# A change to a kernel

A Trainium2 kernel in Tile. Each change is traced through the code before it is run; then its result is given, and at the end why.

## The inputs

From the reference program:

~~~python
D_MODEL = 2048
BATCH = 1
SEQ = 512
DEPTH = 1
CHUNK = 64
N_META = 16
Q_BLOCK = 128
EPS = 1e-6
NEG_BIG = -1e30
MLA_HEADS = 8
Q_LORA = 512
KV_LORA = 512
NOPE_DIM = 128
ROPE_DIM = 64
V_DIM = 128
ROPE_THETA = 10000.0
SB_HEADS = 8
SB_HEAD_DIM = 128
A_WIDTH = MLA_HEADS * V_DIM
B_WIDTH = SB_HEADS * SB_HEAD_DIM
IN_SPLITS = (Q_LORA, KV_LORA, ROPE_DIM, B_WIDTH, B_WIDTH, B_WIDTH, D_MODEL, D_MODEL)
IN_COLS = sum(IN_SPLITS)
PEER_HEADS = 8
PEER_NKEYS = 128
PEER_N_EXPERTS = PEER_NKEYS * PEER_NKEYS
PEER_TOPK = 16
PEER_QDIM = 256
PEER_HALF = PEER_QDIM // 2
PEER_BLOCK = 128
kernel_name = "hybrid_mla_stickbreaking_peer_block"
_drawn_inputs = setup_inputs
def setup_inputs(seed: int = 0) -> dict:
    key = jax.random.key(seed)
    ks = jax.random.split(key, 20)
    f32 = jnp.float32
    def nrm(k, shape, scale):
        return jax.random.normal(k, shape, f32) * scale
    def gain(k, shape):
        return 1.0 + 0.05 * jax.random.normal(k, shape, f32)
    offsets = jax.random.randint(ks[1], (BATCH, 1), 0, 64) * CHUNK
    positions = (offsets + jnp.arange(SEQ, dtype=jnp.int32)[None, :]).astype(jnp.int32)
    return {
        "x": nrm(ks[0], (BATCH, SEQ, D_MODEL), 1.0),
        "positions": positions,
        "meta_tokens": nrm(ks[2], (N_META, D_MODEL), 1.0),
        "norm_mix_g": gain(ks[3], (DEPTH, D_MODEL)),
        "w_in": nrm(ks[4], (DEPTH, D_MODEL, IN_COLS), D_MODEL ** -0.5),
        "mla_q_norm_g": gain(ks[5], (DEPTH, Q_LORA)),
        "mla_w_uq": nrm(ks[6], (DEPTH, Q_LORA, MLA_HEADS * (NOPE_DIM + ROPE_DIM)), Q_LORA ** -0.5),
        "mla_kv_norm_g": gain(ks[7], (DEPTH, KV_LORA)),
        "mla_w_uk": nrm(ks[8], (DEPTH, KV_LORA, MLA_HEADS * NOPE_DIM), KV_LORA ** -0.5),
        "mla_w_uv": nrm(ks[9], (DEPTH, KV_LORA, MLA_HEADS * V_DIM), KV_LORA ** -0.5),
        "w_branch_a": nrm(ks[10], (DEPTH, A_WIDTH, D_MODEL), A_WIDTH ** -0.5),
        "w_branch_b": nrm(ks[11], (DEPTH, B_WIDTH, D_MODEL), B_WIDTH ** -0.5),
        "w_out": nrm(ks[12], (DEPTH, D_MODEL, D_MODEL), D_MODEL ** -0.5),
        "norm_ffn_g": gain(ks[13], (DEPTH, D_MODEL)),
        "peer_w_q": nrm(ks[14], (DEPTH, D_MODEL, PEER_HEADS * PEER_QDIM), D_MODEL ** -0.5),
        "peer_sub_keys": nrm(ks[15], (DEPTH, PEER_HEADS, 2, PEER_NKEYS, PEER_HALF), PEER_HALF ** -0.5),
        "peer_u": nrm(ks[16], (DEPTH, PEER_N_EXPERTS, D_MODEL), D_MODEL ** -0.5),
        "peer_v": nrm(ks[17], (DEPTH, PEER_N_EXPERTS, D_MODEL), 0.2),
        "final_norm_g": gain(ks[18], (D_MODEL,)),
    }
def setup_inputs(seed=0):
    import zlib
    import numpy as np
    out = dict(_drawn_inputs(seed))
    spreads = {}
    factors = {'mla_q_norm_g': 8.0, 'mla_kv_norm_g': 7.213, 'norm_ffn_g': 8.0}
    for name, (base, spread) in spreads.items():
        noise = np.random.default_rng([zlib.crc32(name.encode()), seed]).standard_normal(out[name].shape)
        drawn = base * np.exp(spread * noise) if base else spread * noise
        out[name] = __import__('jax').numpy.asarray(drawn.astype(out[name].dtype))
    for name, factor in factors.items():
        out[name] = (out[name] * factor).astype(out[name].dtype)
    return out
~~~

## The kernel

This version passes the check below. Parts that the changes do not touch are left out, as marked.

~~~python
import math
from contextlib import ExitStack
import numpy as np
import concourse.bass as bass
import concourse.tile as tile
from concourse import mybir
F32 = mybir.dt.float32
F32R = mybir.dt.float32r
BF16 = mybir.dt.bfloat16
F16 = mybir.dt.float16
I32 = mybir.dt.int32
U32 = mybir.dt.uint32
# ... lines 13 to 15 left out
PSUM = bass.MemoryType.PSUM
DRAM = bass.MemoryType.DRAM
NOSYNC = mybir.DependencyInfo(mybir.DependencyClass.NoSync, mybir.DependencyReason.DATA)
SYNC = mybir.DependencyInfo(mybir.DependencyClass.Sync, mybir.DependencyReason.DATA)
P = 128
D = 2048
KC = D // P
SEQ = 512
META = 16
LEN = SEQ + META
XW = 576
EPS = 1e-6
NEG = -1e30
H = 8
QL = 512
ROPE = 64
NK = 128
# ... lines 33 to 47 stand in the diff
STAY = (6, 7)
STEPS = [[(g, q) for q in ((0, 1, 2) if i % 2 == 0 else (3, 4, 5)) for g in (i - 1, i) if 0 <= g < NG] +
         [(i, q) for q in STAY if i < NG] for i in range(NG + 1)]
BLOCKS = [b for step in STEPS for b in step]
assert len(set(BLOCKS)) == len(BLOCKS) == 8 * NG
IN_SPLITS = (512, 512, 64, 1024, 1024, 1024, D, D)
OFFS = np.cumsum((0,) + IN_SPLITS)
CONST = {}
MIXER_CONST = ("perm", "freq", "sign", "halfpi")
EARLY_CONST = ("tri", "neg")
def _constants():
    p = np.arange(P)
    cols = {
# ... lines 61 to 67 left out
        "iota": np.arange(TOPK)[None, :] * np.ones((P, 1)),
        "first": np.where(np.arange(TOPK) < 4, 16 * np.arange(TOPK), 48 + 4 * np.arange(TOPK))[None, :] * np.ones((P, 1)),
# ... lines 70 to 74 left out
    for part in range(3):
        arrs, o = [], 0
        for k, v in cols.items():
            if part == (1 if k in MIXER_CONST else 2 if k in EARLY_CONST else 0):
                v = np.asarray(v, np.float64).astype(np.float32)
                CONST[k] = (part, o, o + v.shape[1])
                o += v.shape[1]
                arrs.append(v)
        out.append(np.ascontiguousarray(np.concatenate(arrs, axis=1)))
# ... lines 84 to 89 left out
SELECT = np.concatenate([np.arange(P)[:, None] * n // P == np.arange(n)[None, :] for n in NS[1:]], axis=1).astype(np.float32)
# ... lines 91 to 114 left out
def _layout(x, positions, meta_tokens, norm_mix_g, w_in, mla_q_norm_g, mla_w_uq, mla_kv_norm_g,
# ... lines 116 to 120 left out
    sub, u, v = f(peer_sub_keys)[0], f(peer_u)[0], f(peer_v)[0]
# ... lines 122 to 124 left out
    def half(w, hf):
# ... lines 126 to 161 left out
    for i, n in enumerate(FRONT):
        front[i] = tile_of(*n)
    ut = u.reshape(NK, NK, 2, 8, P).transpose(0, 2, 4, 3, 1).reshape(NK * 2, P, 1024)
    vb = v.reshape(NG, GRP, P, 8, 256).transpose(0, 3, 2, 1, 4).reshape(NG, 8, P, 1024)
    vb = np.stack([vb[b] for b in BLOCKS])
    xt = np.concatenate([f(meta_tokens), f(x)[0]], axis=0).T.reshape(KC, P, LEN)
    pos = np.concatenate([np.arange(META, dtype=np.int32), f(positions)[0].astype(np.int32)])
    gains = np.concatenate([f(g).reshape(-1, P).T for g in
                            (norm_mix_g, mla_q_norm_g, mla_kv_norm_g, norm_ffn_g, final_norm_g)], axis=1)
    c = np.ascontiguousarray
    return {"front": front, "ut": c(ut), "vb": c(vb), "u": c(u), "v": c(v), "xt": c(xt),
            "pos": c(pos[None]), "gains": c(gains), "mla_mask": MLA_MASK, "select": SELECT, "const": CONST_ARR[0], "const_m": CONST_ARR[1], "const_e": CONST_ARR[2],
            "iota": c(np.broadcast_to(np.arange(P, dtype=np.float32), (P, P)))}
def _two_pi_pieces(scale):
    out, rest = [], 2.0 * math.pi * scale
    for _ in range(4):
# ... lines 178 to 188 left out
def body(tc, nc, a, dbg=None):
    V, S, T, G, SP = nc.vector, nc.scalar, nc.tensor, nc.gpsimd, nc.sync
    top = ExitStack()
    cp = top.enter_context(tc.tile_pool(name="const", bufs=1, side="left"))
    wp = top.enter_context(tc.tile_pool(name="weights", bufs=3, side="left"))
    pp = top.enter_context(tc.tile_pool(name="psum", bufs=8, space=PSUM))
    dp = top.enter_context(tc.tile_pool(name="dram", bufs=1, space=DRAM))
    def ps_tile(name="ps"):
        return pp.tile([P, 512], F32, name=name, tag="ps")
    more = {"n": 0, "pool": None, "tails": None}
    def raw_half():
        return wp.tile([P, 1024], F32, name="wr", tag="wr", bufs=4)
    def wtile(src, eng=None, parts=False):
        more["n"] += 1
        raw = raw_half()
        if more["tails"] is not None and more["n"] % 5 in (1, 3):
            hi, lo = more["tails"][more["n"] % 5 // 2]
        else:
            w_ = more["pool"] if more["pool"] is not None and more["n"] % 4 == 0 else wp
            hi = w_.tile([P, 1024], F32R, name="wh", tag="wh")
            lo = w_.tile([P, 1024], F32R, name="wl", tag="wl")
        def load(s):
# ... lines 211 to 217 stand in the diff
        return hi, lo
    def front(name, m=0, hf=0, eng=None, parts=False):
        return wtile(a["front"][FIDX[(name, m, hf)]], eng, parts)
    def mm3(ps, wh, wl, xh, xl, start, stop):
        T.matmul(ps, wl, xh, start=start, stop=False)
        T.matmul(ps, wh, xl, start=False, stop=False)
        T.matmul(ps, wh, xh, start=False, stop=stop)
    def split(hi, lo, src, eng=None):
        S.activation(hi, src, AF.Copy)
        (eng or V).tensor_sub(lo, src, hi.bitcast(F32))
    def dump(name, ap):
        if dbg is not None and name in dbg:
            SP.dma_start(dbg[name], ap)
    def ln_exp(after=None):
        ins = S.preload_act_table_set("natural_log_exp_and_others")
        if after is not None:
            tc.add_manual_dep(ins.ins, after.ins.name, NOSYNC, reason="after the last function of another set")
# ... lines 235 to 243 left out
    gates = dp.tile([2, KC, P, SEQ], F32, name="gates")
    ht_d = dp.tile([KC, P, SEQ], F32, name="ht_d")
    gwb_d = dp.tile([NB, P], F32, name="gwb_d")
    eob_d = dp.tile([NB, P], I32, name="eob_d")
    xn_d = dp.tile([NB, D], F32, name="xn_d")
    h_d = dp.tile([NG, P, GRP, ND], F32, name="h_d")
    g_d = dp.tile([NG, P, NBT, GRP, TH], F32, name="g_d")
    def rstd(out, ssq, n, dim, pool, tags=("rs_v", "rs_r", "rs_t"), bufs=None):
        w = n // (2 if n > 512 else 1)
        for c0 in range(0, n, w):
            ps = ps_tile()
            T.matmul(ps[:, :w], ones, ssq[:, c0:c0 + w], start=True, stop=True)
            if tags is None:
# ... lines 257 to 262 left out
            S.activation(t, ps[:, :w], AF.Ln, scale=1.0 / dim, bias=C("eps"))
            V.tensor_scalar(v, ps[:, :w], 1.0 / dim, EPS, ALU.mult, ALU.add)
            S.activation(r0, t, AF.Exp, scale=-0.5)
# ... lines 266 to 280 left out
    lw = low.enter_context(tc.tile_pool(name="low", bufs=1, side="left", reuse_waits="tile"))
# ... lines 282 to 291 left out
    QC = [(META, SEQ)]
# ... lines 293 to 305 left out
    with tc.tile_pool(name="load", bufs=3, side="right") as lp:
        nil = lp.tile([P, SEQ], BF16, name="nil", bufs=1)
        G.memset(nil, 0.0)
        ps = ps_tile()
        for _ in range(9):
# ... lines 311 to 333 left out
        third = proj("cq", 2, QC)
        for c, raw in enumerate(raws):
            sq = S.activation(ssx if c == 0 else raw, raw, AF.Square)
            tc.add_manual_dep(sq.ins, more["xh"].ins.name, NOSYNC, reason="after the parts")
            if c:
                add = V.tensor_add(ssx, ssx, raw)
                tc.add_manual_dep(add.ins, more["xl"].ins.name, NOSYNC, reason="after the parts")
# ... lines 341 to 344 left out
    ap_ = stage.enter_context(tc.tile_pool(name="sba", bufs=1, side="right"))
# ... lines 346 to 350 left out
    def evac(dst, pss, cols):
        for ps, (c0, n) in zip(pss, cols):
            o = c0 - cols[0][0]
            ins = V.tensor_mul(dst[:, o:o + n], ps[:, :n], rx[:, c0:c0 + n])
# ... lines 355 to 407 left out
        for t0, n in ((0, 4), (4, 1)):
# ... lines 409 to 434 left out
        S.activation(ex, ex, AF.Ln, bias=ones[:, :1])
# ... lines 436 to 470 left out
        ps = ps_tile()
# ... lines 472 to 480 left out
    def gate(n):
        for _ in range(n):
            m, gi = gate_todo.pop(0)
            gt = ap_.tile([P, SEQ], F32, name="gt")
            ev = evac(gt, proj(("ga", "gb")[gi], m, QC), QC)
# ... lines 486 to 511 left out
        ln_exp(S.activation(cos_t, k0, AF.Sin, scale=-1.0, bias=C("halfpi")))
# ... lines 513 to 542 left out
    yp = yap.enter_context(tc.tile_pool(name="ya", bufs=1, side="right", reuse_waits="tile"))
# ... lines 544 to 547 left out
    lp = stage.enter_context(tc.tile_pool(name="mla", bufs=1, side="right", reuse_waits="tile"))
# ... lines 549 to 554 left out
    for hi, lo, raw in ((cqh, cql, cqs), (ckh, ckl, ckvs)):
# ... lines 556 to 573 left out
    lq = stage.enter_context(tc.tile_pool(name="rotary", bufs=1, side="left", reuse_waits="tile"))
# ... lines 575 to 632 left out
        (ps,) = lora(qk["w"][0], hj, cqh, cql, [(0, SEQ)])
        split(qnh, qnl, ps)
        yield
        for ps, (c0, n) in zip(lora(qk["w"][1], hj, ckh, ckl, KCOLS), KCOLS):
# ... lines 637 to 639 left out
    def mla_s(h):
# ... lines 641 to 644 left out
        for i in range(4):
# ... lines 646 to 664 left out
            for pi, (c0, n) in enumerate(parts):
                S.activation(pt[:, o + c0:o + c0 + n], pss[pi][:, :n], AF.Exp, bias=nb, scale=at_scale,
                             accum_out=sm[:, pi:pi + 1])
# ... lines 668 to 677 left out
        py = ps_tile()
# ... lines 679 to 712 left out
    for h in range(H):
# ... lines 714 to 719 left out
        run(*([mla_s(h + 1)] if h + 1 < H else []), *([mla_p(h + 2)] if h + 2 < H else []), mla_y(h))
    stage.close()
    hgs = ExitStack()
    stage = ExitStack()
    sp2 = stage.enter_context(tc.tile_pool(name="branch", bufs=1, side="right"))
    ys = [(yah, yal)]
    for n, y in (("b", yb),):
        yh_ = sp2.tile([P, H, SEQ], F32R, name=f"yh_{n}")
        yl_ = sp2.tile([P, H, SEQ], F32R, name=f"yl_{n}")
        for h in range(H):
            split(yh_[:, h], yl_[:, h], y[:, h])
        ys.append((yh_, yl_))
    mixer.close()
    merge = ExitStack()
    bp = merge.enter_context(tc.tile_pool(name="merge", bufs=1, side="left"))
    mgh = bp.tile([P, KC, SEQ], F32R, name="mgh")
    mgl = bp.tile([P, KC, SEQ], F32R, name="mgl")
    for m in range(KC):
        acc = []
        for name, yh_, yl_, gi in (("wa", *ys[0], 0), ("wb", *ys[1], 1)):
            gt = sp2.tile([P, SEQ], F32, name="g2", bufs=4)
            SP.dma_start(gt, gates[gi, m])
            wh, wl = front(name, m)
            ps = ps_tile()
            for k in range(8):
                s = slice(k * P, (k + 1) * P)
                mm3(ps, wh[:, s], wl[:, s], yh_[:, k], yl_[:, k], k == 0, k == 7)
            sg = S.activation(gt, gt, AF.Sigmoid)
            V.tensor_mul(gt, gt, ps)
            acc.append(gt)
        G.tensor_add(acc[0], acc[0], acc[1])
        split(mgh[:, m], mgl[:, m], acc[0])
    ln_exp(sg)
    stage.close()
    yap.close()
    xp_ = top.enter_context(tc.tile_pool(name="natural", bufs=1, side="right"))
    xg = xp_.tile([P, D], F32, name="xg")
    xgb = xp_.tile([P, D], F32, name="xgb")
    hgp = hgs.enter_context(tc.tile_pool(name="hg", bufs=1, side="right"))
    hgh = hgp.tile([P, KC, SEQ], F32R, name="hgh")
    hgl = hgp.tile([P, KC, SEQ], F32R, name="hgl")
# ... lines 761 to 767 stand in the diff
            pt_ = ps_tile()
            for j, (x_, w) in enumerate(((xg, P), (xgb, NB))):
                T.transpose(pt_[:w, j * P:(j + 1) * P], gr[:, j, :w], ident)
                S.activation(x_[:w, m * P:(m + 1) * P], pt_[:w, j * P:(j + 1) * P], AF.Copy)
        for m in range(KC):
            xr = op.tile([P, SEQ], F32, name="xr", bufs=3)
            SP.dma_start(xr, a["xt"][m][:, META:])
            ps = ps_tile()
            for hf in range(2):
                wh, wl = front("wo", m, hf)
                for k in range(8):
                    s = slice(k * P, (k + 1) * P)
                    kk = hf * 8 + k
                    mm3(ps, wh[:, s], wl[:, s], mgh[:, kk], mgl[:, kk], kk == 0, kk == KC - 1)
            V.tensor_add(xr, xr, ps)
            S.dma_start(ht_d[m], xr)
            gm = gain("ffn")[:, m:m + 1]
            if m == KC - 1:
                sq = op.tile([P, SEQ], F32, name="hsq")
                S.activation(sq, xr, AF.Square)
                V.tensor_add(rh_, rh_, sq)
            S.activation(hgh[:, m], xr, AF.Copy, scale=gm)
            V.scalar_tensor_tensor(hgl[:, m], xr, gm, hgh[:, m].bitcast(F32), ALU.mult, ALU.subtract)
            if m < KC - 1:
                sq = rh_ if m == 0 else op.tile([P, SEQ], F32, name="hsq")
                G.tensor_mul(sq, xr, xr)
                if m:
                    G.tensor_add(rh_, rh_, sq)
            gr = op.tile([P, 2, P], F32, name="gr") if m < KC - 1 else gr_last
            V.tensor_scalar(gr[:, 0], xr[:, TA:], gm, None, ALU.mult)
            V.tensor_scalar(gr[:, 1, :NB], xr[:, ND:TA], gm, None, ALU.mult)
            late.append((m, gr))
            if m:
                natural(*late.pop(0))
    last_natural = late.pop(0)
    merge.close()
    if dbg is not None and "h1" in dbg:
        SP.dma_start(dbg["h1"], ht_d)
    rt = ExitStack()
    rp = rt.enter_context(tc.tile_pool(name="routes", bufs=1, side="left"))
    act = rp.tile([P, P], F32, name="act")
    gw_all = rp.tile([P, 4, P], F32, name="gw_all")
    eo = rp.tile([P, P], I32, name="eo")
    actb = rp.tile([P, NB], F32, name="actb")
    gwb = rp.tile([P, NB], F32, name="gwb")
    eob = rp.tile([P, NB], I32, name="eob")
    stage = ExitStack()
    rk = stage.enter_context(tc.tile_pool(name="rank", bufs=1, side="right"))
    lists = rk.tile([P, D], F32, name="lists")
    v1, i1 = (lists[:, c * D // 2:(c + 1) * D // 2].rearrange("p (t h k) -> p t h k", t=4, h=16) for c in range(2))
    i1 = i1.bitcast(U32)
    def top16(vals, idx, src, n):
        wk = rk.tile([P, NK], F32, name="wk")[:, :n]
        V.max(vals[:, :8], src)
        V.max_index(idx[:, :8], vals[:, :8], src)
        V.match_replace(wk, vals[:, :8], src, -3.0e38)
        V.max(vals[:, 8:], wk)
        V.max_index(idx[:, 8:], vals[:, 8:], wk)
    iota = C("iota")
    sh2 = [P, H, TOPK]
# ... lines 828 to 836 stand in the diff
        shp = [P, 2, TOPK, TOPK]
        tv = pool.tile([P, H, TOPK], F32, name="tv", bufs=1)
        ef = keys[ti] = pool.tile([P, 2, H, TOPK], F32, name="ef", bufs=1)
        for h0 in range(0, H, n):
            hs = slice(2 * h0, 2 * (h0 + n))
            vv, ii = (t[:, ti, hs].rearrange("p (h c) k -> p h c k", c=2) for t in (v1, i1))
            i1f = pool.tile([P, 4, 2, TOPK], F32, name="i1f", bufs=1)[:, :n]
            V.tensor_copy(i1f, ii)
            cand = pool.tile([P, 512], F32, name="cand", bufs=1)[:, :n * 112].rearrange("p (h x) -> p h x", x=112)
            for x0, a0, na, nb in ((0, 0, 4, 16), (64, 4, 12, 4)):
                V.tensor_tensor(cand[:, :, x0:x0 + na * nb].rearrange("p h (a b) -> p h a b", b=nb),
                                vv[:, :, 0, a0:a0 + na, None].to_broadcast([P, n, na, nb]),
                                vv[:, :, 1, None, :nb].to_broadcast([P, n, na, nb]), ALU.add)
            step = pool.tile([P, 4, TOPK], F32, name="step", bufs=1)[:, :n]
            V.tensor_copy(step[:, :, :1], i1f[:, :, 0, :1])
            V.tensor_sub(step[:, :, 1:], i1f[:, :, 0, 1:], i1f[:, :, 0, :TOPK - 1])
            yield
            tp = pool.tile([P, 4, TOPK], U32, name="tp", bufs=1)[:, :n]
            for h in range(n):
                top16(tv[:, h0 + h], tp[:, h], cand[:, h], 112)
                yield
            pf, pb = (pool.tile([P, 4, TOPK], F32, name=x, bufs=1)[:, :n] for x in ("pf", "pb"))
            tmp = pool.tile([P, 512], F32, name="tmp", tag="cand", bufs=1)[:, :2 * n * TOPK]
            tmp = tmp.rearrange("p (c h k) -> p c h k", c=2, k=TOPK)
# ... lines 861 to 866 left out
            V.scalar_tensor_tensor(p12, pf, 64.0, p12, ALU.is_ge, ALU.mult)
            V.tensor_sub(pb, pb, p12)
            yield
            for c, (place, table, op_) in enumerate(((pf, C("first"), ALU.is_ge), (pb, iota, ALU.is_equal))):
                for h in range(0, n, 2):
                    oh = pool.tile([P, 512], F32, name="oh", tag="cand", bufs=1).rearrange("p (h k a) -> p h k a", h=2, k=TOPK)
                    key = step[:, h:h + 2] if c == 0 else i1f[:, h:h + 2, 1]
                    V.tensor_tensor(oh, place[:, h:h + 2, :, None].to_broadcast(shp), table[:, None, None, :].to_broadcast(shp), op_)
                    yield
# ... lines 876 to 887 stand in the diff
        sm = pool.tile([P, H], F32, name="gsum", bufs=1)
        V.reduce_sum(sm, gw, axis=AX.X)
# ... lines 890 to 900 stand in the diff
            wh, wl = wtile(a["ut"][2 * e + hf])
            for kc in range(8):
                s = slice(kc * P, (kc + 1) * P)
                kk = hf * 8 + kc
# ... lines 905 to 912 stand in the diff
            G.dma_start(t, ht_d[len(raws)][:, :ND])
            raws.append(t)
        sk = {}
        def scores(hc, qh, ql):
            ps = ps_tile()
            skh, skl = sk["now"]
            s = slice(hc % 8 * P, (hc % 8 + 1) * P)
            for ti in range(4):
                t = slice(ti * P, (ti + 1) * P)
                mm3(ps[:, t], qh[:, t], ql[:, t], skh[:, s], skl[:, s], True, True)
            sc = sp_.tile([P, 4, NK], F32, name="sc")
            S.activation(sc, ps.rearrange("p (t n) -> p t n", n=NK), AF.Copy)
            for ti in (3, 2, 0, 1):
                top16(v1[:, ti, hc], i1[:, ti, hc], sc[:, ti], NK)
            if hc % 4 == 3:
                for _ in range(10):
                    next(early, None)
        late = []
        wq = {(0, hf): front("wq", 0, hf, G if hf else V) for hf in range(2)}
        for _ in range(KC):
            raw_in()
        for hc in range(16):
            ps = ps_tile()
            for hf in range(2):
                wh, wl = wq.pop((hc, hf)) if (hc, hf) in wq else front("wq", hc, hf, G if hf else V)
                for k in range(8):
                    s = slice(k * P, (k + 1) * P)
                    kk = hf * 8 + k
                    mm3(ps, wh[:, s], wl[:, s], hgh[:, kk], hgl[:, kk], kk == 0, kk == KC - 1)
                    if (hc, kk) == (0, 3):
                        rstd(rh_, rh_, SEQ, D, sp_, ("qf", "sc", "sc"))
            qh = sp_.tile([P, SEQ], F32R, name="pqh")
            ql = sp_.tile([P, SEQ], F32R, name="pql")
            qf = sp_.tile([P, SEQ], F32, name="qf")
            if hc == 0:
                for hf in range(2):
                    wq[1, hf] = front("wq", 1, hf)
                for m in range(KC):
                    V.scalar_tensor_tensor(raws[m], raws[m], gain("ffn")[:, m:m + 1], rh_[:, :ND], ALU.mult, ALU.mult)
# ... lines 952 to 957 stand in the diff
                S.dma_start(xn_d, xgb[:NB])
            split(qh, ql, qf)
            late.append((hc, qh, ql))
            if hc == 1:
                V.memset(rh_[:, :ND], 1.0)
            if hc == 4:
# ... lines 964 to 979 stand in the diff
                skl = sp_.tile([P, 1024], F32R, name="skl", bufs=1)
# ... lines 981 to 992 stand in the diff
    SP.dma_start(iota_f, a["iota"])
    iota_b = gr_last[:, 0].bitcast(F16).rearrange("p (k t) -> p k t", t=2)
    S.activation(iota_b, iota_f[:, :, None].to_broadcast([P, P, 2]), AF.Copy)
    keys_b = gr_last[:, 1].bitcast(F16).rearrange("p (c t) -> p c t", c=2)
    more_oh = up.tile([P, 2, 2, P, 2], F16, name="more_oh", bufs=1)
# ... lines 998 to 1004 stand in the diff
    def gates_of(ti):
        ef = keys[ti]
        ps = ps_tile()
        for j, src in enumerate((ef[:, 0].rearrange("p h k -> p (h k)"), ef[:, 1].rearrange("p h k -> p (h k)"),
                                 gw_all[:, ti])):
            T.transpose(ps[:, j * P:(j + 1) * P], src, ident)
        S.activation(keys_b, ps[:, :2 * P].rearrange("p (c t) -> p c t", c=2), AF.Copy)
        w, rest = ps[:, 2 * P:3 * P], ps[:, 3 * P:]
        V.tensor_scalar(piece, w, GW, None, ALU.mult)
        wt = gw_all[:, ti], wt_low
        V.tensor_copy(wt[0], piece)
        V.scalar_tensor_tensor(rest, w, GW, wt[0], ALU.mult, ALU.subtract)
# ... lines 1017 to 1019 left out
        n = min(P, ND - ti * P)
        m = n // 2
        for p in range(m + 5):
            q0 = p - 4
            if q0 >= 0 and q0 % 2 == 0 and q0 < m:
                bank = ps_tile()
                for q in range(q0, min(q0 + 2, m)):
                    for t in range(2):
                        o = ((q - q0) * 2 + t) * P
                        for c in (1, 0):
                            T.matmul(bank[:, o:o + P], ohs[q % 4][:, 1, :, t], wos[:, q % 4, c, :, t],
                                     start=c == 1, stop=c == 0)
                banks.append((bank, ti * P + 2 * q0, min(4, n - 2 * q0)))
            if p < m:
                V.tensor_tensor(ohs[p % 4], keys_b[:, :, None, 2 * p:2 * p + 2].to_broadcast([P, 2, P, 2]),
                                iota_b[:, None].to_broadcast([P, 2, P, 2]), ALU.is_equal)
            yield
            gate_out()
            if p < m:
                for t in range(2):
                    for c in range(2):
# ... lines 1041 to 1047 stand in the diff
                return
            ps, tok, w = banks.pop(0)
# ... lines 1050 to 1060 stand in the diff
    def routing():
        for ti in (2, 0, 1):
            yield from route(ti, 4, rk)
            routed.append(ti)
            while routed:
                yield
    def gating():
        for _ in range(NT):
            while not routed:
                yield
            g_ = gates_of(routed[0])
            next(g_)
            routed.pop()
            yield
            yield from g_
        while banks:
            gate_out(1)
            yield
        gs["gated"] = True
# ... lines 1080 to 1142 stand in the diff
    held = {}
    def group_in(g):
        if g not in held:
            ht = hin_tile()
            SP.dma_start(ht, h_d[g])
            held[g] = [ht, group_g(g)]
# ... lines 1149 to 1156 stand in the diff
            row_step(more["lo"], 7 if gs["six"] is not None and gs["six"] + 5 <= n < OWN - 7 else 5 if n < OWN - 5 else 3)
    more["tails"] = [(Tail(hgh, k), Tail(hgl, k)) for k in (0, 8)]
    for e in range(NK):
        g = e // GRP
        if e == NK // 2:
            spread_rows()
        if e == NK - 4:
            assert next(steps, steps) is steps and next(gate_steps, steps) is steps
            assert gs["done"] >= OWN
            group_in(0)
        def beside(hf):
            next(gate_steps, None)
            if hf == 0:
# ... lines 1170 to 1177 stand in the diff
                beside(hf)
        else:
            ps = u_products(e, beside)
        hb = up.tile([P, ND], F32, name="hb")
        more["gelu"] = S.activation(hb, ps[:, :ND], AF.Gelu)
        S.dma_start(h_d[g][:, e % GRP], hb)
        if e == NK - 2:
            gated(*held[0])
            parts = {0: [vi.tile([P, D], F32R, name=x, tag=t)[:, :GRP * ND].rearrange("p (j t) -> p j t", t=ND)
                         for x, t in (("vah", "gin"), ("val", "hin"))]}
            split(*parts[0], held.pop(0)[0])
        if e == NK - 1:
            group_in(1)
        rows_due(e + 0.5)
    assert gs["done"] == NU
    more["tails"] = None
    stage.close()
    hgs.close()
    fin = ExitStack()
    ap2 = fin.enter_context(tc.tile_pool(name="acc", bufs=1, side="right", reuse_waits="tile"))
    vp = fin.enter_context(tc.tile_pool(name="vp", bufs=2, side="left", reuse_waits="tile"))
    more["pool"] = fin.enter_context(tc.tile_pool(name="weights_v", bufs=1, side="left", reuse_waits="tile"))
# ... lines 1200 to 1205 stand in the diff
        for c0 in range(0, KC, 8):
            ps = ps_tile()
            for c in range(8):
                T.matmul(ps[:, c * n:(c + 1) * n], y(c0 + c), sel, start=True, stop=True)
            V.tensor_add(acc[:, c0:c0 + 8, cols], acc[:, c0:c0 + 8, cols],
                         ps[:, :8 * n].rearrange("p (c t) -> p c t", t=n))
    def group_split(g):
        parts[g] = [vp.tile([P, GRP, ND], F32R, name=x, bufs=3) for x in ("vah", "val")]
        split(*parts[g], held.pop(g)[0])
    n = 0
    gs["pool"] = vp
    ssf = ap2.tile([P, SEQ], F32, name="ssf")
    rf = ap2.tile([P, SEQ], F32, name="rf")
    def fin_add(c, t0, t1, first):
        t = slice(t0, t1)
        sq = ssf if first else vp.tile([P, SEQ], F32, name="fsq", bufs=1)
        S.activation(sq[:, t], acc[:, c, t], AF.Square)
        if not first:
            V.tensor_add(ssf[:, t], ssf[:, t], sq[:, t])
    def fin_out(t0, t1):
        sc = vp.tile([P, D], F32, name="sc", tag="row", bufs=1).rearrange("p (k t) -> p k t", t=SEQ)
        rstd(rf[:, t0:t1], ssf[:, t0:t1], t1 - t0, D, [sc[:, k] for k in range(3)], None)
        for c0, n in ((0, 1), (1, 2), (3, 3), (6, 3), (9, 3), (12, 2), (14, 1), (15, 1)):
            for c in range(c0, c0 + n):
                V.scalar_tensor_tensor(acc[:, c, t0:t1], acc[:, c, t0:t1], gain("fin")[:, c:c + 1],
                                       rf[:, t0:t1], ALU.mult, ALU.mult)
            SP.dma_start(a["out"][c0:c0 + n, :, t0:t1].rearrange("k p t -> p k t"), acc[:, c0:c0 + n, t0:t1])
    banks_of, begun, done = {}, {STAY[0] * 2 + c for c in range(4)}, []
    def residual(c, dst, t):
        ld = S.dma_start(dst, ht_d[c][:, t])
        tc.add_manual_dep(ld.ins, more["last"].ins.name, NOSYNC, reason="keeps the loads spread")
    at = 0
    for i, step in enumerate(STEPS):
        if i == NG - 1:
            assert gs["done"] == len(todo)
            ln_exp(more["last"])
            gather_sums(lambda c: xgb[:, c * P:(c + 1) * P], BC[1], select[:, :NS[1]])
            for c in range(0, KC, 4):
                ps = ps_tile()
                for j in range(4):
                    T.transpose(ps[:, j * P:(j + 1) * P], xg[:, (c + j) * P:(c + j + 1) * P], ident)
                V.tensor_add(acc[:, c:c + 4, TA:], acc[:, c:c + 4, TA:], ps.rearrange("p (j t) -> p j t", t=P))
                for j in range(4):
                    fin_add(c + j, ND, SEQ, c + j == 0)
        for qi, (g, q8) in enumerate(step):
            wh, wl = wtile(a["vb"][at])
            at += 1
            if i + 1 < NG and qi == QM:
                gated(*held[i + 1])
            if qi == 0 and 3 <= i < 15:
                hres = vp.tile([P, ND], F32, name="hres", bufs=1)
                residual(i - 3, hres, slice(0, ND))
# ... lines 1258 to 1266 stand in the diff
            if qi == 6 and 3 <= i < 15:
                follows(V.tensor_add(acc[:, i - 3, :ND], acc[:, i - 3, :ND], hres), "not before its load is due")
            if i + 1 < NG and qi == (QS if i else 4):
                group_split(i + 1)
                if i + 2 < NG:
                    group_in(i + 2)
            for dc in range(2):
                c = q8 * 2 + dc
                goes_on = c in banks_of
                stays = g < NG - 1 and (q8 in STAY or (g + 1, q8) in step)
                ps = banks_of.pop(c) if goes_on else ps_tile()
                ah, al = parts[g]
                for j in range(GRP):
                    s = slice(j * 256 + dc * P, j * 256 + (dc + 1) * P)
                    mm3(ps[:, :ND], wh[:, s], wl[:, s], ah[:, j], al[:, j], j == 0 and not goes_on,
                        j == GRP - 1 and not stays)
                if stays:
                    banks_of[c] = ps
                    mark = more["lo"]
                elif c not in begun:
                    begun.add(c)
                    mark = V.tensor_copy(acc[:, c, :ND], ps[:, :ND])
                else:
                    mark = V.tensor_add(acc[:, c, :ND], acc[:, c, :ND], ps[:, :ND])
                n += 1
                while gs["done"] < len(todo) and gs["done"] - NU <= np.interp(n, *PACE_V):
                    row_step(mark, 4)
                if i >= NG - 1 and not stays:
                    fin_add(c, 0, ND, not done)
                    done.append(c)
            if (i, qi) == (NG - 1, 2):
                fin_out(ND, SEQ)
    assert sorted(done) == list(range(KC))
    fin_out(0, ND)
    fin.close()
    rt.close()
    top.close()
def kernel(**inputs):
# ... lines 1305 to 1310 left out
    aps["out"] = nc.dram_tensor("out", (KC, P, SEQ), F32, kind="ExternalOutput").ap()
# ... lines 1312 to 1314 left out
    y = np.asarray(r.results[0]["out"]).reshape(D, SEQ)
    return np.ascontiguousarray(y.T).reshape(1, SEQ, D)
~~~

## The check

Each version is built for the chip and then run in the instruction-level simulator with its race detector on. The run must end, and the outputs must be finite and agree with the reference within bounds. A version can fail by a data race, a semaphore race, a deadlock, NaN or inf, wrong values, a read of memory that it has not written, or a refusal by the build. The simulator fills memory that was never written with NaN and refuses most reads of bytes that still belong to an earlier tile. Tile gives a tile its slot at its first write; tiles of one tag take their slots in the order in which the code first writes them, while other ready work may be reordered; a deadlock over slots is found when the kernel is built.

## Change 1, to the kernel above

~~~diff
--- before.py
+++ after.py
@@ -33,15 +33,15 @@
 NE = NK * NK
 TOPK = 16
 TA = SEQ - P
-NS = 128, 32, 16
-NB = NS[1] + NS[2]
+NS = 128, 32, 16, 8
+NB = sum(NS[1:])
 ND = TA - NB
-BC = slice(ND, ND + NS[2]), slice(ND + NS[2], TA)
+BO = [sum(NS[i + 1:]) for i in range(len(NS))]
+BC = [slice(ND + BO[i], ND + BO[i] + n) for i, n in enumerate(NS)]
 NT = 3
 GRP = 4
 TB, TH = 32, 16
-NBT = ND // TH
-assert ND % TH == 0
+NBT = -(-ND // TH)
 GW = 32768.0
 QM, QS = 3, 5
 NG = NK // GRP
@@ -211,7 +211,9 @@
             SP.dma_start(raw[:, s], src[:, s])
             r = raw[:, s].rearrange("p (k c) -> p k c", c=P) if isinstance(hi, Tail) else raw[:, s]
             more["last"] = S.activation(hi[:, s], r, AF.Copy)
-            more["lo"] = (eng or V).tensor_sub(lo[:, s], r, hi[:, s].bitcast(F32))
+            sub = (eng or V).tensor_sub(lo[:, s], r, hi[:, s].bitcast(F32))
+            if eng is not G:
+                more["lo"] = sub
         if parts:
             return hi, lo, load
         load(slice(0, 1024))
@@ -761,7 +763,7 @@
     rh_ = hgp.tile([P, SEQ], F32, name="rh_")
     gr_last = hgp.tile([P, 2, P], F32, name="gr_last")
     rcol = hgp.tile([P, 1], F32, name="rcol")
-    rcolb = hgp.tile([P, 2], F32, name="rcolb")
+    rcolb = hgp.tile([P, 4], F32, name="rcolb")
     with tc.tile_pool(name="outp", bufs=2, side="right") as op:
         late = []
         def natural(m, gr):
@@ -828,9 +830,10 @@
     er = rk.tile([P, P], I32, name="er")
     keys = {}
     def spread_rows():
-        for o, t0, n in ((0, NS[2], NS[1]), (NS[1], 0, NS[2])):
+        for (o, _), t0, n in zip(cuts, BO[1:], NS[1:]):
             for to, src in ((eob, eob_d), (gwb, gwb_d)):
                 SP.dma_start(to[:, o:o + n], src[t0:t0 + n].rearrange("t (r k) -> (t r) k", r=P // n))
+    cuts = [(sum(NS[1:i]), sum(NS[1:i + 1])) for i in range(1, len(NS))]
     def copies(dst, t0, n):
         SP.dma_start(dst, xn_d[t0:t0 + n, None, :].to_broadcast([n, P // n, D]))
     def route(ti, n, pool):
@@ -876,12 +879,11 @@
                     V.tensor_tensor(oh, oh, key[:, :, None, :].to_broadcast(shp), ALU.mult)
                     yield
                     V.reduce_sum(ef[:, c, h0 + h:h0 + h + 2], oh, axis=AX.X)
+                    if ti == 3 and c and h == n - 2:
+                        e_ = pool.tile([P, n, TOPK], F32, name="e_", bufs=1)
+                        V.scalar_tensor_tensor(e_, ef[:, 0, h0:h0 + n], float(NK), ef[:, 1, h0:h0 + n], ALU.mult, ALU.add)
+                        V.tensor_copy(eo[:, h0 * TOPK:(h0 + n) * TOPK], e_.rearrange("p h k -> p (h k)"))
                     yield
-        e_ = pool.tile([P, H, TOPK], F32, name="e_", bufs=1)
-        V.scalar_tensor_tensor(e_, ef[:, 0], float(NK), ef[:, 1], ALU.mult, ALU.add)
-        ev = e_.rearrange("p h k -> p (h k)")
-        if ti == 3:
-            V.tensor_copy(eo, ev)
         gw = gw_all[:, ti].rearrange("p (h k) -> p h k", k=TOPK)
         V.tensor_tensor(gw, tv, tv[:, :, :1].to_broadcast(sh2), ALU.subtract)
         S.activation(gw, gw, AF.Exp)
@@ -890,11 +892,75 @@
         V.reciprocal(sm, sm)
         V.tensor_tensor(gw, gw, sm[:, :, None].to_broadcast(sh2), ALU.mult)
         if ti == NT - 1:
-            V.tensor_copy(er, ev)
+            e_ = pool.tile([P, H, TOPK], F32, name="e_", bufs=1)
+            V.scalar_tensor_tensor(e_, ef[:, 0], float(NK), ef[:, 1], ALU.mult, ALU.add)
+            V.tensor_copy(er, e_.rearrange("p h k -> p (h k)"))
             b0 = ND - (NT - 1) * P
             SP.dma_start(eob_d, er[b0:])
             SP.dma_start(gwb_d, gw_all[b0:, NT - 1])
     early = route(3, 2, rk)
+    NR = sum(NS)
+    slots = [[(i, k) for k in range(n)] for i, n in enumerate(NS)]
+    NU = 200
+    todo = [("u", *s) for i in range(3) for s in slots[i]]
+    todo += [("v", *s) for s in slots[0][:NU - NR]] + [("u", *s) for s in slots[3]]
+    todo += [("v", *s) for s in slots[3] + slots[0][NU - NR:NU - NR + 44] + slots[2] + slots[0][NU - NR + 44:] + slots[1]]
+    PACE = (0, 14, 60, 124, NK - 0.5), (11, 26, 94, 194.5, NU)
+    PACE_V = (0, 64, 488), (0, 20, 2 * NR - NU)
+    OWN = NU - 9
+    xs, ys = [xg, xgb, lists, lists], [xg, xgb]
+    acts = [act] + [actb[:, a:b] for a, b in cuts]
+    gws = [gw_all[:, 3]] + [gwb[:, a:b] for a, b in cuts]
+    eos = [eo] + [eob[:, a:b] for a, b in cuts]
+    rcols = [rcol] + [rcolb[:, j:j + 1] for j in range(len(cuts))]
+    gs = {"sent": 0, "done": 0, "pool": None, "gated": False, "six": None, "third": False, "x": 1, "rows": None, "vi": None}
+    rows = {}
+    def send():
+        n = gs["sent"]
+        src, part, k = todo[n]
+        if gs["gated"] and gs["six"] is None:
+            gs["six"] = n
+        if gs["vi"] is None:
+            tag = "rows"
+        elif n < OWN and gs["six"] is not None:
+            tag = ("rows", "hin", "gin", "rows", "hin", "gin", "rows")[(n - gs["six"]) % 7]
+        else:
+            tag = ("rows", "hin")[n % 5 % 2] if n < OWN else "rows"
+        if tag != "rows":
+            row = gs["vi"].tile([P, D], F32, name="row", tag=tag)
+        elif gs["pool"] is not None and n % 4 == 0:
+            row = gs["pool"].tile([P, D], F32, name="row", bufs=1)
+        else:
+            row = gs["rows"].tile([P, D], F32, name="row")
+        G.indirect_dma_start(out=row, out_offset=None, in_=a[src],
+                             in_offset=bass.IndirectOffsetOnAxis(ap=eos[part][:, k:k + 1], axis=0))
+        rows[n] = row
+        gs["sent"] += 1
+    def row_step(mark, lead):
+        n = gs["done"]
+        while gs["sent"] < min(len(todo), n + lead):
+            send()
+        (src, part, k), row = todo[n], rows.pop(n)
+        w = acts[part][:, k:k + 1]
+        if src == "u":
+            assert part < 2 or gs["x"] == part
+            ins = V.scalar_tensor_tensor(row, row, 1.0, xs[part], ALU.mult, ALU.mult, accum_out=w)
+        else:
+            y = ys[min(part, 2)]
+            if part > 1:
+                row = row.rearrange("p (c d) -> p c d", d=P)
+            if k == 0:
+                ins = V.tensor_scalar(y, row, w, None, ALU.mult)
+            else:
+                ins = V.scalar_tensor_tensor(y, row, w, y, ALU.mult, ALU.add)
+        tc.add_manual_dep(ins.ins, mark.ins.name, NOSYNC, reason="keeps the gathers spread")
+        gs["done"] += 1
+        if gs["done"] == sum(NS[:3]) + 8:
+            gs["x"] = 3
+            copies(lists, BO[3], NS[3])
+        if src == "u" and k == NS[part] - 1:
+            S.activation(acts[part], acts[part], AF.Gelu, scale=rcols[part])
+            V.tensor_mul(acts[part], acts[part], gws[part])
     def u_products(e, beside=lambda hf: None):
         ps = ps_tile()
         for hf in range(2):
@@ -905,8 +971,9 @@
                 mm3(ps[:, :ND], wh[:, s], wl[:, s], hgh[:, kk, :ND], hgl[:, kk, :ND], kk == 0, kk == KC - 1)
             beside(hf)
         return ps
-    with tc.tile_pool(name="score", bufs=2, side="left") as sp_, \
-            tc.tile_pool(name="normed", bufs=KC, side="right") as xn:
+    normed = ExitStack()
+    xn = normed.enter_context(tc.tile_pool(name="normed", bufs=KC, side="left"))
+    with tc.tile_pool(name="score", bufs=2, side="right") as sp_:
         raws = []
         def raw_in():
             t = xn.tile([P, ND], F32, name="xn")
@@ -952,6 +1019,8 @@
             if hc == 1:
                 for m in range(KC):
                     split(hgh[:, m, :ND], hgl[:, m, :ND], raws[m])
+                normed.close()
+                gs["rows"] = rt.enter_context(tc.tile_pool(name="rows", bufs=3, side="left"))
             V.tensor_mul(qf, ps, rh_)
             if hc == 0:
                 natural(*last_natural)
@@ -964,16 +1033,16 @@
                 pt_ = ps_tile()
                 rr = sp_.tile([P, 4, NK], F32, name="sc")
                 T.transpose(pt_[:, :P], rh_[:, TA:], ident)
-                for j, (t, n) in enumerate(zip((BC[1], BC[0]), NS[1:])):
+                for j, (t, n) in enumerate(zip(BC[1:], NS[1:])):
                     V.tensor_copy(rr[:, j].rearrange("p (t r) -> p t r", r=P // n), rh_[:, t, None].to_broadcast([P, n, P // n]))
                     T.transpose(pt_[:, (j + 1) * P:(j + 2) * P], rr[:, j], ident)
                 V.tensor_copy(rcol, pt_[:, :1])
-                for j in range(2):
+                for j in range(len(NS) - 1):
                     V.tensor_copy(rcolb[:, j:j + 1], pt_[:, (j + 1) * P:(j + 1) * P + 1])
             if hc:
                 scores(*late.pop(0))
             if hc == 1:
-                copies(xgb, NS[2], NS[1])
+                copies(xgb, BO[1], NS[1])
             if hc % 8 == 0:
                 wr_ = raw_half()
                 skh = sp_.tile([P, 1024], F32R, name="skh", bufs=1)
@@ -981,12 +1050,17 @@
                 SP.dma_start(wr_, a["front"][FIDX[("sub", hc // 8, 0)]])
                 split(skh, skl, wr_)
                 sk["now"] = (skh, skl)
+            if hc == 4:
+                for _ in range(3):
+                    send()
+            if hc > 4:
+                row_step(more["lo"], 3)
         ahead = u_products(0)
         scores(*late.pop(0))
     vi = rt.enter_context(tc.tile_pool(name="vi", bufs=2, side="left"))
+    gs["vi"] = vi
     def hin_tile():
         return vi.tile([P, D], F32, name="hin", tag="hin")[:, :GRP * ND].rearrange("p (j t) -> p j t", t=ND)
-    rw = rt.enter_context(tc.tile_pool(name="rows", bufs=3, side="left"))
     up = stage.enter_context(tc.tile_pool(name="up", bufs=2, side="left"))
     gb = {}
     iota_f = raw_half()[:, :P]
@@ -998,7 +1072,7 @@
     ohs = [x[:, i] for x in (rh_.bitcast(F16).rearrange("p (i c k t) -> p i c k t", i=2, c=2, t=2), more_oh) for i in range(2)]
     wos = up.tile([P, 4, 2, P, 2], F16, name="wos", bufs=1)
     piece = more_oh.rearrange("p i c k t -> p (i c k t)")[:, :P]
-    wt_low = up.tile([P, P], F32, name="wt_low", bufs=1)
+    wt_low = er.bitcast(F32)
     def after_gelu(ins):
         if "gelu" in more:
             tc.add_manual_dep(ins.ins, more["gelu"].ins.name, NOSYNC, reason="not before its block")
@@ -1041,7 +1115,6 @@
                         after_gelu(S.activation(wos[:, p % 4, c, :, t], ohs[p % 4][:, 0, :, t], AF.Copy,
                                                 scale=wt[c][:, 2 * p + t:2 * p + t + 1]))
     banks = []
-    gs = {"sent": 0, "done": 0, "pool": None, "gated": False, "six": None, "third": False}
     def gate_out(hold=3):
         for _ in range(min(2, len(banks))):
             if banks[0][1] % TB == 0 and len(banks) < hold:
@@ -1050,11 +1123,14 @@
             b, o = tok // TB, tok % TB
             if o == 0:
                 gb["now"] = [vi.tile([P, TB // TH, NK // 2, TH], F32, name="gb", tag="gin") for _ in range(2)]
+                if ND - tok < TH:
+                    for half in gb["now"]:
+                        V.memset(half[:, 0, :, ND - tok:], 0.0)
             for hf, half in enumerate(gb["now"]):
                 after_gelu(S.activation(half[:, o // TH, :, o % TH:o % TH + w],
                                         ps.rearrange("p (t f i) -> p f i t", t=4, f=2)[:, hf, :, :w], AF.Copy,
                                         scale=1.0 / GW))
-                if (o + w) % TH == 0:
+                if (o + w) % TH == 0 or tok + w == ND:
                     G.dma_start(g_d[hf * NG // 2:(hf + 1) * NG // 2, :, tok // TH].rearrange("g p j t -> p g (j t)"),
                                 half[:, o // TH].rearrange("p (g j) t -> p g (j t)", j=GRP))
     routed = []
@@ -1080,63 +1156,8 @@
     for _ in early:
         pass
     steps, gate_steps = routing(), gating()
-    NR = sum(NS)
-    slots = [[(i, k) for k in range(n)] for i, n in enumerate(NS)]
-    todo = [("u", *s) for i in range(3) for s in slots[i]]
-    todo += [("v", *s) for s in slots[0][:8] + slots[2] + slots[0][8:] + slots[1]]
-    NU = NR + 8
-    PACE = (2, 14, 60, 124, NK - 0.5), (0, 10, 76, 178.5, NU)
-    PACE_V = (0, 64, 488), (0, 20, 2 * NR - NU)
-    OWN = 175
-    xs, ys = [xg, xgb, lists], [xg, xgb]
-    acts = [act, actb[:, :NS[1]], actb[:, NS[1]:]]
-    gws = [gw_all[:, 3], gwb[:, :NS[1]], gwb[:, NS[1]:]]
-    eos = [eo, eob[:, :NS[1]], eob[:, NS[1]:]]
-    rcols = [rcol, rcolb[:, :1], rcolb[:, 1:]]
-    rows = {}
-    def send():
-        n = gs["sent"]
-        src, part, k = todo[n]
-        if gs["gated"] and gs["six"] is None:
-            gs["six"] = n
-        if n < OWN and gs["six"] is not None:
-            tag = ("rows", "hin", "gin", "rows", "hin", "gin", "rows")[(n - gs["six"]) % 7]
-        else:
-            tag = ("rows", "hin")[n % 5 % 2] if n < OWN else "rows"
-        if tag != "rows":
-            row = vi.tile([P, D], F32, name="row", tag=tag)
-        elif gs["pool"] is not None and n % 4 == 0:
-            row = gs["pool"].tile([P, D], F32, name="row", bufs=1)
-        else:
-            row = rw.tile([P, D], F32, name="row")
-        G.indirect_dma_start(out=row, out_offset=None, in_=a[src],
-                             in_offset=bass.IndirectOffsetOnAxis(ap=eos[part][:, k:k + 1], axis=0))
-        rows[n] = row
-        gs["sent"] += 1
-    def row_step(mark, lead):
-        n = gs["done"]
-        while gs["sent"] < min(len(todo), n + lead):
-            send()
-        (src, part, k), row = todo[n], rows.pop(n)
-        w = acts[part][:, k:k + 1]
-        if src == "u":
-            assert part < 2 or gs["third"]
-            ins = V.scalar_tensor_tensor(row, row, 1.0, xs[part], ALU.mult, ALU.mult, accum_out=w)
-        else:
-            y = ys[part]
-            if part == 2:
-                row = row.rearrange("p (c d) -> p c d", d=P)
-            if k == 0:
-                ins = V.tensor_scalar(y, row, w, None, ALU.mult)
-            else:
-                ins = V.scalar_tensor_tensor(y, row, w, y, ALU.mult, ALU.add)
-        tc.add_manual_dep(ins.ins, mark.ins.name, NOSYNC, reason="keeps the gathers spread")
-        gs["done"] += 1
-        if src == "u" and k == NS[part] - 1:
-            S.activation(acts[part], acts[part], AF.Gelu, scale=rcols[part])
-            V.tensor_mul(acts[part], acts[part], gws[part])
     def group_g(g):
-        gt = vi.tile([P, D], F32, name="gin", tag="gin")[:, :GRP * ND]
+        gt = vi.tile([P, D], F32, name="gin", tag="gin")[:, :NBT * GRP * TH]
         gt = gt.rearrange("p (b j t) -> p b j t", j=GRP, t=TH)
         SP.dma_start(gt, g_d[g])
         return gt
@@ -1149,8 +1170,11 @@
     def follows(ins, what):
         tc.add_manual_dep(ins.ins, more["lo"].ins.name, NOSYNC, reason=what)
     def gated(h, g):
-        q = h.rearrange("p j (b t) -> p b j t", t=TH)
-        follows(V.tensor_mul(q, q, g), "not before its loads are due")
+        n = ND // TH
+        q = h[:, :, :n * TH].rearrange("p j (b t) -> p b j t", t=TH)
+        follows(V.tensor_mul(q, q, g[:, :n]), "not before its loads are due")
+        q = h[:, :, n * TH:]
+        follows(V.tensor_mul(q, q, g[:, n, :, :ND - n * TH]), "not before its loads are due")
     def rows_due(pos):
         while gs["done"] < np.interp(pos, PACE[0], PACE[1]):
             n = gs["done"]
@@ -1170,8 +1194,8 @@
                 rows_due(e)
             for _ in range(hf if e < 8 else 1 if e < 24 or e % 2 else hf):
                 if next(steps, steps) is steps and not gs["third"]:
-                    gs["third"] = True
-                    copies(lists, 0, NS[2])
+                    gs["third"], gs["x"] = True, 2
+                    copies(lists, BO[2], NS[2])
         if e == 0:
             ps = ahead
             for hf in range(2):
@@ -1200,6 +1224,7 @@
     acc = ap2.tile([P, KC, SEQ], F32, name="acc")
     ys.append(acc[:, :, TA:])
     select = ap2.tile([P, NB], F32, name="select")
+    last_sums = ap2.tile([P, KC, NS[3]], F32, name="last_sums")
     SP.dma_start(select, a["select"])
     def gather_sums(y, cols, sel):
         n = cols.stop - cols.start
@@ -1258,9 +1283,16 @@
                 residual(i - 3, acc[:, i - 3, ND:TA], slice(ND, TA))
             if qi == 0 and 15 <= i < 19:
                 residual(i - 3, acc[:, i - 3, :TA], slice(0, TA))
+            if (i, qi) == (5, 0):
+                assert NU + NS[3] < gs["done"] and gs["sent"] < NU + NS[3] + 44
+                ps = ps_tile()
+                for c in range(KC):
+                    T.matmul(ps[:, c * NS[3]:(c + 1) * NS[3]], acc[:, c, TA:], select[:, cuts[2][0]:], start=True, stop=True)
+                V.tensor_copy(last_sums, ps[:, :KC * NS[3]].rearrange("p (c t) -> p c t", t=NS[3]))
             if (i, qi) == (20, 0):
-                assert gs["done"] > NU + NS[2]
-                gather_sums(lambda c: acc[:, c, TA:], BC[0], select[:, NS[1]:])
+                assert gs["done"] > NU + NS[3] + 44 + NS[2]
+                gather_sums(lambda c: acc[:, c, TA:], BC[2], select[:, cuts[1][0]:cuts[1][1]])
+                V.tensor_add(acc[:, :, BC[3]], acc[:, :, BC[3]], last_sums)
             if qi in (0, 3) and 21 <= i < 29:
                 c = 2 * (i - 21) + qi // 3
                 residual(c, acc[:, c, TA:], slice(TA, SEQ))
~~~

### Trace

1. Hunks in order.
- Constants: NS gains 8. NB=56, ND=328, BO=[56,24,8,0], BC[1]=352:384, BC[2]=336:352, BC[3]=328:336, NBT=21.
- `wtile`: `more["lo"]` is set only by VectorE subtractions.
- `rcolb` becomes [P,4].
- `spread_rows`: three parts, cuts=[(0,32),(32,48),(48,56)].
- `route`: `eo` written per head pair; `e_` for `er` moved.
- `todo`, PACE, `send`, `row_step` moved ahead of the score stage; NU=200, OWN=191; `copies(lists, BO[3], ...)`.
- Pool `normed` goes left, `score` right; `normed.close()` and pool `rows` open at hc=1.
- `rr`/`pt_`/`rcolb` loop over three parts; `copies(xgb, 24, 32)`.
- 3 sends at hc=4, one `row_step` per hc>4.
- `gs["vi"]`; `wt_low` aliases `er`.
- `gate_out`: memset and DMA of a partial block; `group_g` 1344 columns; `gated` split in two.
- `copies(lists, 8, 16)`; `last_sums`; select matmuls at (5,0); add at (20,0).

2. Shapes. `hin` 4·328=1312, `gin` 21·4·16=1344, both ≤2048. b0=328−256=72, so `er[72:]` has 56 rows = NB. SELECT has 32+16+8=56 columns. `rr[:, 2]` is 8×16=128; transposes fill `pt_` 0..512, one bank, closed singles. `rcolb` columns 0..2 are written and only those are in `rcols`. `copies(lists,0,8)` broadcasts [8,16,D] to 128 rows. All agree.

3. Is `eo` written before the early gathers? With n=2 each h0 has yields: 1 + 2 (top16) + 1 + 3 + 3 = 10 printed (lines 861-866 left out). The `eo` copy sits before the tenth, so `next(early)` ×10 covers one pair. `scores(3)` runs at hc=4, before `if hc == 4: send()`, and writes `eo[:, 0:32]`. hc=5..15 do 11 steps; with lead 3 the last, n=10, sends through k=12, below 32. PACE starts at 11, equal to done. `scores(15)` after the loop finishes columns 96..127. `xg` is completed by `natural(*last_natural)` at hc=0. `more["lo"]` at those steps is the VectorE subtraction of `front("wq", hc, 0, V)`, traced earlier. Closed.

4. `e_` tag, bufs=1: four [P,2,16] tiles, then one [P,8,16]; the slot is sized to the largest and each is read before the next write. No hold.

5. `lists` reuse. `v1`/`i1` live in it until routing ends. Trips of `routing`: each `route(ti,4)` yields 2×(1+4+1+6+6)=36, plus a few waits, about 112 in all. Supply: e<8 gives 8, e 8..23 gives 32, then 3 per two e; 72 more are reached near e=72. `copies(lists, 8, 16)` then follows, `x`=2. Part 2 starts at n=160, pos ≈ 60+66/1.57=102, so the assert holds. Part 2 is n=160..175; n=176..191 are v part 0; at done=184 the part-3 copy overwrites `lists` after its last part-2 read, which Tile orders on that tile. u part 3 is n=192..199 with `x`=3. `todo` length: 176+16+8+8+44+16+68+32=368=2·NR.

6. `spread_rows` at e=64 against the `eob_d` write: ti=2 is routed first, done by e≈22. Part 1 sends begin at n=128, triggered near done=122, pos≈78. `actb` columns: each part's Gelu runs at k=NS−1 on its own slice; v part 3 (n=200) follows n=199. Ordered.

7. `wt_low = er.bitcast(F32)`. `er` is written in route(2), read by the DMA into `eob_d`, then overwritten in `gates_of(2)` (lines 1017-1019 left out). It is one tile, so the write waits on the DMA read. `er` is written once in `route`, and `rk` stays open until `stage.close()`.

8. Partial gate block. ti=2: n=72, m=36, banks at tok 256..324, each w=4. tok=320: o=0, ND−tok=8<16, memset of columns 8..15 of `half[:, 0]`; copies write 0..3 and (tok 324) 4..7; 324+4=328 fires the DMA to block 20. All 16 columns are written. ti=0 restarts at tok 0, o=0. Blocks 0..20 of `g_d` are all written. `gated`: n=20, tail `h[:, :, 320:328]` times `g[:, 20, :, :8]`, shapes [P,4,8]. The memset is the tile's first write, just ahead of the copies, in code order. The last banks: `gate_out(1)` drains any.

9. Tag tail near OWN. Lead 7 holds for n<184: n=183 sends through 189. At n=186 with lead 3 nothing is sent; n=188 sends 190, n=189 sends 191 (`rows`). `assert gs["done"] >= OWN` at e=124: done after `rows_due(123.5)` is ⌈194.5−0.79⌉=194≥191, so every `hin`/`gin` row is consumed before `group_in(0)`. Seven in flight need 3 rows, 2 hin, 2 gin: the pattern has exactly that. Before `six`, lead 5 gives 3 rows + 2 hin; at the switch from all-`rows` n=11,12 are rows, 13 hin, 14 rows, 15 rows: a fourth `rows` tile at step n=11. It waits for row 11's read, traced right after and not dependent on row 15, so it only stalls. Final done=200=NU at pos 127.5.

10. V-phase asserts. Step 0 has 5 blocks, steps 1..31 have 8; n at (i,0) is 10+16(i−1). At (5,0) n=74: interp=20+10·148/424=23.5, done=224, sent ≤227. 208<224 and 227<252 hold. Part 3 (n=200..207) has finished in `acc[:, :, TA:]`; part 2 starts overwriting at n=252, traced after the matmul reads. At (20,0) n=314: 20+250·0.349=107.3, done=308>268. At i=31 n=490, done=368. The constant 2·NR−NU=168 agrees.

11. (5,0) matmuls: fp32 operands as in `gather_sums`, 16 singles of 8 columns in a fresh bank; `start=True` clears bits only, the data stay (the Trainium skill, "PSUM — Partial Sum Buffer"). `select[:, 48:]` is 8 wide. Banks: the STAY banks are 4, at qi=0 no other is held yet, so one is free. `acc[:, :, 328:336]` is written by residual loads into `ND:TA` for c=0..11 (i=3..14) and `:TA` for c=12..15 (i=15..18), all before i=20; `last_sums` is added after them. The first write of `acc[:, :, TA:]` is k=0 `tensor_scalar` at n=200.

12. Pools. Left stack: `routes`, `normed`, closed at hc=1, then `rows`, `vi`, `up`; releases stay last-in first-out. Right: `hg`, `rank`, `score`. `raws` are last read by the hc=1 splits, before `normed.close()`. `rows` needs 3×8=24 KiB against 16×1312 B=20.5 KiB for `normed`: about 3.5 KiB more during scoring. `up` loses 576 B; `acc` gains 512 B plus 32 B while `vah`/`val` shrink by 768 B. The full total cannot be formed from the printed lines. `rows` tiles are first written at hc=4 in bytes that `raws` held; the pool release precedes them in the trace.

13. No certain fault was found. The riskiest new accesses are the early gathers reading `eo`, closed by `V.tensor_copy(eo[:, h0 * TOPK:...])` in the tenth yield of `scores(3)`, and the `rows` writes over `normed`, closed by `normed.close()`. A space refusal in the score stage stays possible but is unshown. The version is expected to pass.

Verdict before the run: it passes the check (chance of passing: 77 in 100).

### Result

The version passed the check. It also gave the right result on a Trainium2 chip.

## Why change 1 passed

A near version read memory that it had not written, or went out of bounds:

~~~text
RuntimeError: Attempt to read data for sbuf tensor gb_16962 (id: 1918) accessed memory that's potentially conflicting with
  - gb_15682 (line 1125, 
~~~

From that version to this one:

~~~diff
--- before.py
+++ after.py
@@ -1073,5 +1073,5 @@
     wos = up.tile([P, 4, 2, P, 2], F16, name="wos", bufs=1)
     piece = more_oh.rearrange("p i c k t -> p (i c k t)")[:, :P]
-    wt_low = up.tile([P, P], F32, name="wt_low", bufs=1)
+    wt_low = er.bitcast(F32)
     def after_gelu(ins):
         if "gelu" in more:
@@ -1124,4 +1124,7 @@
             if o == 0:
                 gb["now"] = [vi.tile([P, TB // TH, NK // 2, TH], F32, name="gb", tag="gin") for _ in range(2)]
+                if ND - tok < TH:
+                    for half in gb["now"]:
+                        V.memset(half[:, 0, :, ND - tok:], 0.0)
             for hf, half in enumerate(gb["now"]):
                 after_gelu(S.activation(half[:, o // TH, :, o % TH:o % TH + w],
~~~

With `NS = 128, 32, 16, 8`, ND is 384−56 = 328 = 20·16+8. The old `assert ND % TH == 0` is gone, and the last of the 21 gate blocks is half full.

For `tok` = 320 the ScalarE copies fill columns 0..3 and, at 324, columns 4..7 of `half[:, 0]`. The new test `tok + w == ND` then fires a DMA whose source is `half[:, o // TH]` with all 16 columns.

The line that keeps this right is `V.memset(half[:, 0, :, ND - tok:], 0.0)` under `if ND - tok < TH`. It writes columns 8..15 under the new tile's name before the DMA reads them.

The near version lacks the memset. Its message reports a read of `gb_16962` meeting bytes of `gb_15682`, an earlier tile of the same `gin` slots. The reader is likely that `G.dma_start` into `g_d`; the message does not name the instruction.

The rule comes from the check and the message: most reads of bytes that still belong to an earlier tile are refused, this one among them. In the kernel before the change ND was 336 = 21·16, so the copies filled every block.

`gated` uses only `g[:, n, :, :ND - n * TH]`, so those stale columns likely would not reach the output on a chip (not run).

The trace in hindsight. Step 8 decided it: the memset covers columns 8..15 of the partial block.

Step 9 is false at "Lead 7 holds for n<184: n=183 sends through 189". By the printed yields, at two gate steps per `e`, `gating` ends near e=116, when about 182 rows are done; `six` is then about 186 and `gs["six"] + 5 <= n < OWN - 7` never holds. Lead 5 holds up to n=185: n=183 sends through 187, n=185 sends 189. The sends quoted under lead 3 and the count at the switch (11, 12, 14 and 15 in `rows`) stand.

Step 5 is false at "a few waits, about 112 in all" and "near e=72". After `route(1)`, `while routed: yield` also waits until `gating` has finished the 69 yields of `gates_of(0)`, so routing ends near e=81. That is still before part 2 starts at pos 102, so its conclusion holds.

Steps 3, 5 and 7 rested on left-out lines (yield counts, the `wt_low` write). The result settles the space doubt of step 12: the build fits.

To carry over. When a change makes a token count stop dividing the block width and a DMA still moves whole blocks out of a recycled slot, check that the tail columns are written under the new tile's name before that DMA.
